# A change to a kernel

A Trainium2 kernel in Tile. Each change is traced through the code before it is run; then its result is given, and at the end why.

## The inputs

From the reference program:

~~~python
D_MODEL = 1024
BATCH = 1
SEQ = 256
DEPTH = 1
HEAD_DIM = 64
SB_HEADS = (D_MODEL // 2) // HEAD_DIM
DIFF_HEADS = (D_MODEL // 2) // (2 * HEAD_DIM)
SB_WIDTH = SB_HEADS * HEAD_DIM
DIFF_WIDTH = DIFF_HEADS * 2 * HEAD_DIM
MIX_WIDTH = SB_WIDTH + DIFF_WIDTH
IN_WIDTH = 3 * MIX_WIDTH
D_FF = -(-8 * D_MODEL // (3 * 256)) * 256
Q_BLOCK = 128
ROPE_THETA = 10000.0
NORM_EPS = 1e-6
SUBLN_EPS = 1e-5
DEPTH_2 = 2
N_Q_HEADS = 8
N_KV_HEADS = 2
Q_PER_KV = N_Q_HEADS // N_KV_HEADS
WINDOW = 128
ATTN_BLOCK = 128
ATTN_Q_WIDTH = N_Q_HEADS * HEAD_DIM
ATTN_KV_WIDTH = N_KV_HEADS * HEAD_DIM
N_RET_HEADS = 8
RET_KEY_DIM = 32
RET_VAL_DIM = 64
RET_CHUNK = 128
RET_QK_WIDTH = N_RET_HEADS * RET_KEY_DIM
RET_V_WIDTH = N_RET_HEADS * RET_VAL_DIM
D_FF_DENSE = 2816
N_EXPERTS = 8
TOP_K = 2
D_FF_EXPERT = 1408
N_DENSE_LAYERS = (DEPTH_2 + 1) // 2
N_MOE_LAYERS = DEPTH_2 // 2
IN_WIDTH_2 = sum(IN_SIZES)
DEEPNORM_ALPHA = (2 * DEPTH_2) ** 0.25
DEEPNORM_BETA = (8 * DEPTH_2) ** -0.25
def setup_inputs(seed=0):
    out = dict(first_inputs(seed))
    for name, value in second_inputs(seed + 1).items():
        if name != "x":
            out[name + "_2"] = value
    return out
def setup_inputs(seed=0):
    import zlib
    import numpy as np
    out = dict(_drawn_inputs(seed))
    spreads = {}
    factors = {'diff_q_norm_g': 4.317,
     'diff_k_norm_g': 5.42,
     'lambda_q1': 55.884,
     'lambda_k2': 2.822,
     'diff_subln_g': 4.792,
     'ffn_norm_g': 4.291,
     'ln_emb_g_2': 2.692,
     'ln_emb_b_2': 2.697,
     'b_gate_2': 52.355,
     'sink_logits_2': 61.75,
     'decay_fwd_2': 21.896,
     'decay_bwd_2': 22.016,
     'w_o_attn_2': 2.729,
     'router_b_2': 52.558}
    for name, (base, spread) in spreads.items():
        noise = np.random.default_rng([zlib.crc32(name.encode()), seed]).standard_normal(out[name].shape)
        drawn = base * np.exp(spread * noise) if base else spread * noise
        out[name] = jnp.asarray(drawn.astype(out[name].dtype))
    for name, factor in factors.items():
        out[name] = (out[name] * factor).astype(out[name].dtype)
    return out
~~~

## The kernel

This version passes the check below. Parts that the changes do not touch are left out, as marked.

~~~python
import math
from collections import deque
from itertools import cycle
from contextlib import ExitStack
import numpy as np
import concourse.bass as bass
import concourse.tile as tile
from concourse import mybir
from concourse._compat import with_exitstack
import concourse._compat as _compat
def _warn_once_fixed(msg, *args, **kwargs):
    kwargs.pop("level", None)
# ... lines 13 to 24 left out
P = 128
# ... lines 26 to 30 left out
NE = 8
NEG = -1.0e30
ALPHA = 4.0 ** 0.25
# ... lines 34 to 37 left out
PLACES = NE + 1 + MORE
KEEP = 3 * P
EXP_LN = "natural_log_exp_and_others"
YROW = [0] + [i * (P + 1) + 64 for i in range(1, NE)]
YROWS = YROW[-1] + P + 1
_C = {}
def _const_pack():
# ... lines 45 to 63 left out
    half = 32
    inv = (np.float32(10000.0) ** (-np.arange(half, dtype=np.float32) / np.float32(half))).astype(np.float32)
# ... lines 66 to 73 left out
    for n, a in cols.items():
# ... lines 75 to 77 left out
        arrs.append(a)
# ... lines 79 to 95 left out
class Weights:
    def __init__(self, b, plan):
        self.b, self.plan = b, plan
        self.pieces, self.where = [], []
        for i, (name, r0, kt, c0, n, perm, phase) in enumerate(plan or []):
            for k in range(0, kt, rows_of(n)):
                self.pieces.append((i, k, min(rows_of(n), kt - k), n, perm))
                self.where.append(phase)
# ... lines 104 to 108 left out
        self.raw, self.conv = {}, {}
# ... lines 110 to 113 left out
        self.arenas = [b.rawt]
        self.rp = 0, 0
        self.room = [max(1024, p[3]) for p in self.pieces]
        self.pos = {}
        self.at = 0
        self.dry = plan is None
        self.list = []
        self.ap = None
    def want(self, name, r0, kt, c0, n, perm=False):
        if self.dry:
            self.list.append((name, r0, kt, c0, n, perm, (self.b.nphase, self.b.extra, self.b.tail)))
            return [(min(rows_of(n), kt - k), Null(), Null()) for k in range(0, kt, rows_of(n))]
        out = []
        for k in range(0, kt, rows_of(n)):
# ... lines 128 to 131 left out
            h, l = self.conv.pop(self.used)
            out.append((kn, h, l))
# ... lines 134 to 137 left out
    def room_for(self):
        name, _, kt, _, n, _, _ = self.plan[self.nraw]
        m = kt * n if name[0][:3] == "moe" else 2048
        r, at = self.rp
        for _ in range(len(self.arenas) + 1):
            if at + m <= self.arenas[r].shape[-1]:
                break
            r, at = (r + 1) % len(self.arenas), 0
# ... lines 146 to 151 stand in the diff
        slot = self.room_for()
        self.rp = slot[0], slot[2]
        raw = self.arenas[slot[0]][:, slot[1]:slot[1] + kt * n].rearrange("p (k c) -> p k c", k=kt)
        w = self.ap(name)
        w = w[r0:r0 + kt * P, c0:c0 + n].rearrange("(k p) c -> p k c", p=P)
        step = 2 if i == 0 and len(self.plan) > 1 else kt
        for k in range(0, kt, step):
            self.b.nc.sync.dma_start(raw[:, k:k + step], w[:, k:k + step])
        self.raw[i] = raw, slot
        self.nraw += 1
    def convert(self):
# ... lines 163 to 166 left out
        src = self.raw[i][0][:, k:k + kn]
        if self.where[self.nconv] is None:
# ... lines 169 to 176 left out
        else:
            assert self.where[self.nconv] == self.b.nphase
            hi, lo = (self.b.tmp.tile([P, 2, 512], F32R, name="wx", tag="wx", bufs=2 * self.b.extra)
# ... lines 180 to 187 left out
        if perm:
            for j in range(kn):
                s = src[:, j].rearrange("p (g i d) -> p i g d", g=2, i=4)
                h, o = (v[:, j, :n].rearrange("p (i g d) -> p i g d", g=2, i=4) for v in (hi, lo))
                nc.scalar.activation(h, s, AF.Copy)
                nc.vector.tensor_sub(o, s, h)
        else:
            nc.scalar.activation(hi[:, :kn, :n], src, AF.Copy)
# ... lines 196 to 199 left out
        if not self.left[i]:
            self.raw.pop(i)
    def pump(self, first=False):
# ... lines 203 to 207 left out
        for _ in range(1 if self.nconv > self.used + 1 else 2):
# ... lines 209 to 212 left out
        while self.nraw < len(self.plan) and self.room_for():
            if self.b.place is None and isinstance(self.plan[self.nraw][0][1:][-1], str):
# ... lines 215 to 218 left out
        for _ in range(0 if self.dry else n):
            self.convert()
    def free(self):
        w = self.where[self.nconv]
        if w is not None and abs(w) != self.b.nphase:
# ... lines 224 to 226 left out
        if w is None:
# ... lines 228 to 232 left out
        at = self.at if self.at + m <= PIECES * 1024 else 0
        return at, at + m
    def clear(self, done):
        at, end = self.spot()
        return all(self.pos[i][1] <= at or self.pos[i][0] >= end
                   for i in range(done, self.nconv) if self.where[i] is None)
class Build:
    def __init__(self, tc, ctx, a, out, stop=None, start=None, plan=None):
        self.tc, self.nc, self.a, self.out = tc, tc.nc, a, out
        self.stop, self.start = stop, start
        pool = lambda name, bufs, **kw: ctx.enter_context(tc.tile_pool(name=name, bufs=bufs, **kw))
        self.const = pool("const", 1)
        self.rawt = pool("raw", 1).tile([P, RAW_BUFS * 2048], F32, name="raw")
# ... lines 246 to 254 left out
        self.W = Weights(self, plan)
        self.W.ap = self.weight
# ... lines 257 to 262 left out
    def weight(self, name):
        ap = self.a[name[0]]
        for i in name[1:]:
            if isinstance(i, str):
                if i not in self.regs:
                    t, j = self.place if i[0] == "p" else self.order, int(i[1:])
                    self.regs[i] = self.nc.sync.value_load(t[0:1, j:j + 1], min_val=0, max_val=NE - 1)
# ... lines 270 to 273 left out
    def phase(self, name, b4, b2, b1, extra=0, ahead=99, tail=0):
# ... lines 275 to 277 left out
        if self.tmp is not None:
            self.tmpcm.__exit__(None, None, None)
        self.tmpcm = self.tc.tile_pool(name=name, bufs=1, reuse_waits="tile")
        self.tmp = self.tmpcm.__enter__()
        self.nb = {"b4": b4, "b2": b2, "b1": b1}
    def spawn(self, g, delay=0):
        def late():
            for _ in range(delay):
                yield
            yield from g
        t = late()
        self.threads.append(t)
        return t
    def step(self):
        for t in list(self.threads):
            if next(t, "end") == "end":
# ... lines 294 to 314 left out
    def _b(self, shape, name, dt, tag, cap):
# ... lines 316 to 319 left out
        t = self.tmp.tile([P, cap], dt, name=name, tag=tag, bufs=self.nb[tag])
# ... lines 321 to 323 left out
    def b2(self, shape, name, dt=F32):
        return self._b(shape, name, dt, "b2", 512)
    def b1(self, shape, name, dt=F32):
        return self._b(shape, name, dt, "b1", 256)
    def vtile(self, name):
        return self.act.tile([P, D], F32, name=name, tag="vec", bufs=3)
# ... lines 330 to 335 left out
    def c(self, n, a=0, b=None):
# ... lines 337 to 339 left out
        return t[:, s + a:e if b is None else s + b]
    def xT_tiles(self, name="xT"):
        h = self.act.tile([P, KD, S], F32R, name=name + "h", tag="xTh", bufs=2)
        l = self.act.tile([P, KD, S], F32R, name=name + "l", tag="xTl", bufs=2)
        return h, l
    def nat_tiles(self, name):
        return [self.act.tile([P, D], F32, name=f"{name}{t}", tag="xnat", bufs=2) for t in range(2)]
# ... lines 347 to 357 left out
    def natural(self, name, c0, n, x, r0=0, kt=KD, k0=0, ps=None, start=True, stop=True, between=None,
                pieces=False, work=None):
        if ps is None:
# ... lines 361 to 421 left out
    def split(self, hi, lo, src, scale=None):
        nc = self.nc
        if scale is None:
            nc.scalar.activation(hi, src, AF.Copy)
            nc.vector.tensor_sub(lo, src, hi)
        else:
            nc.scalar.activation(hi, src, AF.Copy, scale=scale)
            nc.vector.scalar_tensor_tensor(lo, src, scale, hi, op0=OP.mult, op1=OP.subtract)
    def to_T(self, x, src, t, k0=0, nk=KD, scale=None, s0=0, late=None):
        ts = slice(t * P, (t + 1) * P)
        for g in range(0, nk, 4):
# ... lines 433 to 437 left out
            if late is None:
                self.split(hi, lo, ps, scale)
            else:
                self.nc.scalar.activation(hi, ps, AF.Copy)
                late.append(lambda a=(lo, ps, hi): self.nc.vector.tensor_sub(*a))
    def rstd(self, out, ms, eps, n=1):
        nc = self.nc
        nc.gpsimd.tensor_scalar(out, ms, eps, None, op0=OP.add)
        nc.gpsimd.tensor_tensor(out, out, self.mhalf[:, :n], op=OP.pow)
    def vec(self, src, name="vec", eng=None):
        t = self.vtile(name)
        (eng or self.nc.gpsimd).dma_start(t, src[None, :].to_broadcast([P, D]))
        return t
    def bcast(self, src, n, name):
        t = self.small.tile([P, n], F32, name=name, bufs=2)
        self.nc.gpsimd.dma_start(t, src[None, :].to_broadcast([P, n]))
        return t
    def rms_half(self, st, x, hf, dve=False):
        if hf == 0:
            st["ms"] = self.small.tile([P, 2], F32, name="ms")
            st["h"] = self.vtile("h")
        sl = slice(hf * 512, (hf + 1) * 512)
        if dve:
            self.nc.vector.scalar_tensor_tensor(st["h"][:, sl], x[:, sl], 1.0 / 1024.0, x[:, sl], op0=OP.mult,
                                                op1=OP.mult, accum_out=st["ms"][:, hf:hf + 1])
        else:
            self.nc.scalar.activation(st["h"][:, sl], x[:, sl], AF.Square, scale=1.0 / 32.0,
                                      accum_out=st["ms"][:, hf:hf + 1])
    def rms_apply(self, st, x, g):
        nc = self.nc
        ms, h = st["ms"], st["h"]
        rs = self.small.tile([P, 1], F32, name="rs")
        nc.gpsimd.tensor_scalar(rs, ms[:, 0:1], ms[:, 1:2], 1e-6, op0=OP.add, op1=OP.add)
        nc.gpsimd.tensor_tensor(rs, rs, self.mhalf[:, :1], op=OP.pow)
        for i in range(2):
            sl = slice(i * 512, (i + 1) * 512)
            nc.vector.scalar_tensor_tensor(h[:, sl], x[:, sl], rs, g[i] if isinstance(g, list) else g[:, sl],
                                           op0=OP.mult, op1=OP.mult)
        return h
    def ln_half(self, st, x, hf):
        if hf == 0:
            st["st"] = self.small.tile([P, 2, 6], F32, name="lnst")
        self.nc.vector.bn_stats(st["st"][:, hf], x[:, hf * 512:(hf + 1) * 512])
    def ln_stats(self, st):
        mv = self.small.tile([P, 2], F32, name="lnmv")
        self.nc.vector.bn_aggr(mv, st["st"])
        rs = self.small.tile([P, 1], F32, name="rs")
        self.rstd(rs, mv[:, 1:2], 1e-5)
        return mv, rs
    def ln_apply(self, st, x, g, b, o=None, store=None):
        nc = self.nc
        mv, rs = st["mv"] if "mv" in st else self.ln_stats(st)
        o = x if o is None else o
        for i in range(2):
            sl = slice(i * 512, (i + 1) * 512)
            nc.vector.scalar_tensor_tensor(o[:, sl], x[:, sl], mv[:, 0:1], g[:, sl], op0=OP.subtract, op1=OP.mult)
            nc.vector.scalar_tensor_tensor(o[:, sl], o[:, sl], rs, b[:, sl], op0=OP.mult, op1=OP.add)
            if store:
                store(sl, o[:, sl])
    def residual(self, x, scale, ln):
        vecs, st = [], [{}, {}]
        def finish(t, hf=None, ps=None):
            if t is None:
                if ln:
                    vecs.extend(self.vec(v) for v in ln)
                return
            if hf is None:
                if ln:
                    self.ln_apply(st[t], x[t], *vecs)
                return
            sl = slice(hf * 512, (hf + 1) * 512)
            if scale == 1.0:
                self.nc.vector.tensor_add(x[t][:, sl], x[t][:, sl], ps)
            else:
                self.nc.vector.scalar_tensor_tensor(x[t][:, sl], x[t][:, sl], scale, ps, op0=OP.mult, op1=OP.add)
            if ln:
                self.ln_half(st[t], x[t], hf)
        return finish
    def transition(self, gen, acc, finish, T):
        W = self.W
        for t, hf in gen:
            late = []
# ... lines 520 to 531 left out
        W.budget = 0 if T else None
    def setup(self):
# ... lines 534 to 537 left out
        for hf in range(2):
            sl = slice(hf * 512, (hf + 1) * 512)
# ... lines 540 to 586 left out
        for hf in range(2):
# ... lines 588 to 596 left out
    def swiglu_dense(self, xT, T, w1, w3, w2, finish, nextT):
# ... lines 598 to 605 left out
        acc = hT = None
        chunks = [(0, 512), (512, 512), (1024, 256)] + [(c, 512) for c in range(1280, DFF, 512)]
        for i, (c0, n) in enumerate(chunks):
# ... lines 609 to 621 left out
            if i:
# ... lines 623 to 625 left out
                if acc is None:
                    acc = self.accs()
# ... lines 628 to 667 left out
    def block1(self):
# ... lines 669 to 680 left out
        for t in range(2):
            st = {}
# ... lines 683 to 697 left out
        self.W.budget = 0
# ... lines 699 to 727 left out
        acc = self.accs()
        for _ in self.down(wo, acc, 0, 512, [v[:, 0:4] for v in mixT], True, False):
# ... lines 730 to 732 left out
        st, h2 = [{}, {}], {}
        xT2 = self.xT_tiles()
        def finish(t, hf=None, ps=None):
            if hf is None:
                h2[t] = self.rms_apply(st[t], x[t], g2)
                return
            sl = slice(hf * 512, (hf + 1) * 512)
            nc.vector.tensor_add(x[t][:, sl], x[t][:, sl], ps)
            self.rms_half(st[t], x[t], hf)
# ... lines 742 to 753 left out
        def T(t, late=None):
# ... lines 755 to 763 left out
        nc.scalar.activation(sq, ps, AF.Square, scale=0.125)
# ... lines 765 to 800 left out
        nc.scalar.activation(ab, ab, AF.Exp, scale=-1.0)
# ... lines 802 to 828 left out
        for _ in range(3 * t):
# ... lines 830 to 881 left out
        nc.scalar.activation(sq, o, AF.Square, scale=128.0 ** -0.5)
# ... lines 883 to 892 left out
    def log_sigmoid(self, x, shape, name):
# ... lines 894 to 896 left out
        nc.scalar.activation(e, e, AF.Exp, scale=-1.0)
# ... lines 898 to 901 left out
    def decays(self, l):
        lgs = []
        for nm in ("decay_bwd_2", "decay_fwd_2"):
# ... lines 905 to 907 left out
            lgs.append(lg)
            yield
        self.lgs = lgs
    def mixer(self, l, xT, T, finish, nextT):
# ... lines 912 to 917 left out
        tD = self.spawn(self.decays(l), 1)
# ... lines 919 to 923 left out
        for t in range(2):
            pv = ps[t].rearrange("p (h d) -> p h d", h=8)
            mu = self.small.tile([P, 8], F32, name="rvmu")
            nc.vector.tensor_reduce(mu, pv, axis=AX.X, op=OP.add)
# ... lines 928 to 930 left out
            rv.append(v)
# ... lines 932 to 934 left out
        for j in range(2):
            sl = slice(2 * j, 2 * j + 2)
            self.split(aq[0][up, sl], aq[2][up, sl], ps[j][up], 0.125)
            self.split(aq[2][dn, sl], aq[1][dn, sl], ps[j][dn], 0.125)
# ... lines 939 to 950 left out
        tw = [self.spawn(self.windowed(t, aq, ak, sink, yT), 1 + 2 * t) for t in range(2)]
# ... lines 952 to 956 left out
        nc.scalar.activation(self.av, tp, AF.Copy)
# ... lines 958 to 972 left out
        def ret_gate(i):
            d = "fb"[i]
            ps = self.natural(w, 1792 + 512 * i, 512, xT)
            for t in range(2):
                sg[d, t] = self.b2([512], "sg" + d)
                nc.scalar.activation(sg[d, t], ps[t], AF.Copy)
# ... lines 979 to 981 left out
        tr = self.spawn(self.retention(tD, rq, rk, rv, sg, yT), 1)
# ... lines 983 to 991 left out
        def gated(j, name, y):
            nc.scalar.activation(gate[j], gate[j], AF.Tanh, scale=0.5)
            ps = self.transposed((name, l), j % 2 * 512, 512, y, kt=4)
            for i in range(2):
                g = gate[j][:, 2 * i:2 * i + 2]
                nc.vector.scalar_tensor_tensor(g, g, 1.0, ps[i], op0=OP.add, op1=OP.mult)
        merge_gate(2)
        for hf in range(2):
# ... lines 1000 to 1003 left out
        for hf in range(2):
# ... lines 1005 to 1007 left out
            for i in range(2):
                nc.vector.tensor_add(cut(gate[hf], i), cut(gate[hf], i), cut(gate[2 + hf], i))
                nc.scalar.activation(cut(hi, i), cut(gate[hf], i), AF.Copy, scale=0.5)
# ... lines 1011 to 1013 left out
        acc = self.accs()
        for _ in self.down(("w_out_2", l), acc, 0, 512, [v[:, 0:4] for v in mT], True, False):
            pass
        finish(None)
        self.transition(self.down(("w_out_2", l), acc, 512, 512, [v[:, 4:8] for v in mT], False, True),
                        acc, finish, nextT)
    def beside(self, dst, src):
        self.nc.sync.dma_start(dst.bitcast(F32), src.bitcast(F32))
    def pairs(self, ps, scale, twice):
        nc = self.nc
        hi = self.b4([4, S], "rp", F32R)
        lo = self.b4([4, S], "rp", F32R) if twice else self.b2([2, S], "rp", F32R)
        hi, lo = ([v[:, 2 * i:2 * i + 2] for i in range(n)] for v, n in ((hi, 2), (lo, 1 + twice)))
        nc.scalar.activation(hi[0], ps, AF.Copy, scale=scale)
        nc.scalar.activation(hi[1], hi[0], AF.Copy)
        nc.vector.scalar_tensor_tensor(lo[0], ps, scale, hi[0], op0=OP.mult, op1=OP.subtract)
# ... lines 1030 to 1039 left out
    def windowed(self, t, aq, ak, sink, yT):
# ... lines 1041 to 1046 left out
        for g in range(2):
            e.append(self.b4([4, S], "we"))
            for i0 in range(0, 4, 2):
# ... lines 1050 to 1053 left out
                for i in range(2):
                    slope = 2.0 ** (-8.0 * (4 * g + i0 + i + 1) / 8.0)
                    nc.vector.scalar_tensor_tensor(e[g][:, i0 + i], dist, -slope, s[:, i],
                                                   op0=OP.mult, op1=OP.add)
# ... lines 1058 to 1090 left out
        for i in range(4):
# ... lines 1092 to 1097 left out
            nc.scalar.activation(pT, tp, AF.Copy)
# ... lines 1099 to 1105 left out
    def retention(self, tD, rq, rk, rv, sg, yT):
# ... lines 1107 to 1111 left out
        for hg in range(2):
# ... lines 1113 to 1124 left out
            for h4 in range(4):
# ... lines 1126 to 1128 left out
                for i, d in enumerate("bf"):
                    nc.scalar.activation(T[:, i], self.c("dist_" + d), AF.Exp, scale=self.lgs[i][:, h:h + 1])
# ... lines 1131 to 1146 left out
            tails.append(self.spawn(self.ret_tail(hg, y, sg, yT), 1))
        while any(t in self.threads for t in tails):
            yield
    def ret_tail(self, hg, y, sg, yT):
        nc = self.nc
        ns = []
        for t in range(2):
            sq = self.b2([8, 64], "rsq")
            yv = y[t].rearrange("p a b d -> p (a b) d")
            nc.scalar.activation(sq, yv, AF.Square, scale=0.125)
            ms = self.small.tile([P, 8], F32, name="rms_")
            nc.vector.tensor_reduce(ms, sq, axis=AX.X, op=OP.add)
            rs = self.small.tile([P, 8], F32, name="rrs")
            self.rstd(rs, ms, 1e-5, 8)
            ns.append((yv, rs))
# ... lines 1162 to 1171 left out
        sl = slice(hg * 256, (hg + 1) * 256)
        for t in range(2):
            nf = ns[t].rearrange("p (a b) d -> p a (b d)", a=2)
            for i, d in enumerate("fb"):
                nc.vector.tensor_mul(nf[:, i], nf[:, i], sg[d, t][:, sl])
            res.append(self.b1([256], "rres"))
# ... lines 1178 to 1183 left out
    def route_setup(self):
        nc, a = self.nc, self.a
        rw, self.rw = (self.small.tile([P, KD, n * NE], d, name="rw", tag=f"rw{n}", bufs=1)
                       for n, d in ((1, F32), (2, F32R)))
        nc.gpsimd.dma_start(rw, a["router_w_2"][0].rearrange("(k p) e -> p k e", p=P))
        self.split(self.rw[:, :, :NE], self.rw[:, :, NE:], rw)
        self.W.wide[("moe_w1_2", 0, 0), 0] = self.rw
        self.rb = self.bcast(a["router_b_2"][0], NE, "rb")
        r = self.small.tile([P, 33, NE], F32, name="route", bufs=1)
# ... lines 1193 to 1197 left out
    def route_top(self, t, ps):
        nc = self.nc
        iota8 = self.c("iota")[:, :NE]
        lg, v, fx, o1, o2, e = (self.rt[:, 6 + 6 * t + i] for i in range(6))
        nc.scalar.activation(lg, ps, AF.Copy)
# ... lines 1203 to 1212 left out
    def route_gate(self, t):
        nc = self.nc
        v, o1, o2, e = self.top[t]
        nc.scalar.activation(e[:, 1:2], e[:, 0:1], AF.Tanh, scale=0.5)
        for i, o in ((0, o1), (1, o2)):
            nc.gpsimd.tensor_scalar(e[:, 2 + i:3 + i], e[:, 1:2], i - 0.5, 0.5, op0=OP.mult, op1=OP.add)
            nc.gpsimd.tensor_scalar(o, o, e[:, 2 + i:3 + i], None, op0=OP.mult)
        nc.gpsimd.tensor_add(self.gate[:, t], o1, o2)
    def route_rank(self):
# ... lines 1222 to 1224 left out
        rp = self.bank([3, NE], "rk")
        k = dict(skip_group_check=True)
        before, ones = self.c("before"), self.c("ones")
        mm(rp[:, 0], before, sel[:, 0], start=True, stop=True, **k)
        mm(rp[:, 1], ones, sel[:, 0], start=False, stop=False, **k)
        mm(rp[:, 1], before, sel[:, 1], start=False, stop=True, **k)
        mm(rp[:, 2], ones, sel[:, 0], start=False, stop=False, **k)
        mm(rp[:, 2], ones, sel[:, 1], start=False, stop=True, **k)
        nc.vector.scalar_tensor_tensor(self.rank, rp[:, 0:2], 1.0, sel, op0=OP.add, op1=OP.mult)
        nc.vector.tensor_scalar(self.rank, self.rank, -1.0, None, op0=OP.add)
        nc.vector.tensor_copy(self.rt[:, 18], rp[:, 2])
    def route_places(self):
        nc = self.nc
        gp = nc.gpsimd
        iota8 = self.c("iota")[:, :NE]
        keep = lambda shape, name, dt=F32: self.small.tile(shape, dt, name=name, bufs=1)
        key, ks = self.rt[:, 19], self.rt[:, 20]
# ... lines 1242 to 1247 stand in the diff
        self.place = keep([P, NE], "place", I32)
        gp.tensor_copy(self.place, io)
        yield
        pf = self.rt[:, 21]
        gp.tensor_copy(pf, io)
        src = self.rt[:, 28:33]
        gp.tensor_copy(src[:, 0:4], self.rt[:, 0:4])
        gp.tensor_copy(src[:, 4], self.rt[:, 18])
        oh = keep([P, NE, NE], "oh")
        rows = lambda v: v[:, None].to_broadcast([P, NE, NE])
        nc.vector.tensor_tensor(oh, rows(iota8), pf[:, :, None].to_broadcast([P, NE, NE]), op=OP.is_equal)
# ... lines 1259 to 1264 left out
        for t in range(2):
            gp.tensor_scalar(pg[:, 5 + t], self.c("ones")[:, :PLACES], tok, float(t * P), op0=OP.mult, op1=OP.add)
        tmp = keep([P, NE, NE], "ptmp")
        for i in range(5):
            gp.tensor_mul(tmp, oh, rows(src[:, i]))
            nc.vector.tensor_reduce(pg[:, i, :NE], tmp, axis=AX.X, op=OP.add)
            yield
# ... lines 1272 to 1278 stand in the diff
        self.yrow = keep([P, 2, 2], "yrow", I32)
        for t in range(2):
            v, has = keep([P, NE], f"yv{t}"), keep([P, NE], f"yhas{t}")
            gp.tensor_scalar(v, self.prank[:, t, :NE], float(P), None, op0=OP.min)
            gp.tensor_scalar(v[:, 0:1], self.prank[:, t, 0:1], float(P + 64), None, op0=OP.min)
            gp.tensor_scalar(has, self.prank[:, t, :NE], 0.0, None, op0=OP.is_ge)
            gp.tensor_add(v, v, base)
            gp.tensor_mul(v, v, has)
            nc.vector.max(has, v)
            yield
            gp.tensor_scalar(self.yrow[:, t], has[:, 0:2], -1.0, None, op0=OP.add)
# ... lines 1290 to 1292 left out
        gp.tensor_sub(left, pg[:, 4, :NE], room)
        gp.tensor_scalar(left, left, 8.0, 7.0, op0=OP.mult, op1=OP.add)
        gp.tensor_sub(left, left, iota8)
        nc.vector.max(ks, left)
        io = keep([P, NE], "io2", mybir.dt.uint32)
# ... lines 1298 to 1302 left out
        nc.vector.tensor_reduce(no, ks, axis=AX.X, op=OP.add)
        self.order = keep([P, MORE + 1], "order", I32)
        gp.tensor_copy(self.order[:, MORE:], no)
        of = keep([P, MORE], "of")
        for i in range(2):
            gp.tensor_copy(src[:, i], pg[:, i, :NE])
            gp.tensor_sub(src[:, 2 + i], pg[:, 2 + i, :NE], room)
        gp.tensor_copy(src[:, 4], pf)
        for r in range(MORE):
            yield
            gp.tensor_scalar(left, iota8, o[:, r:r + 1], None, op0=OP.is_equal)
            gp.tensor_mul(tmp[:, 0:5], src, left[:, None].to_broadcast([P, 5, NE]))
            nc.vector.tensor_reduce(pg[:, 0:4, NE + 1 + r], tmp[:, 0:4], axis=AX.X, op=OP.add)
            nc.vector.tensor_reduce(of[:, r:r + 1], tmp[:, 4], axis=AX.X, op=OP.add)
        gp.tensor_copy(self.order[:, :MORE], of)
    def slots(self, rank, half=False):
        Pm = self.b1([2, P], "Pm")
        for t in range(2):
            self.nc.gpsimd.tensor_scalar(Pm[:, t], self.iota64 if half else self.c("iota"), rank[t], None,
                                         op0=OP.is_equal)
        return Pm
    def gather(self, x, rank, gate, out, half=False, Pm=None):
        nc = self.nc
        mm = nc.tensor.matmul
        first = Pm is not None
        if not first:
            Pm = self.slots(rank, half)
            yield
            yield
        xh, xl = self.xslot(), None if half else self.xslot()
        w = 64 if half else P
        for k0 in range(0, KD, 4):
# ... lines 1335 to 1342 left out
            self.split(xh[:, ks, :w], xh[:, ks, 64:] if half else xl[:, ks], ps)
            yield
        PT = self.b1([S], "PT", F32R)
        g = self.small.tile([P, 1], F32, name="gslot", bufs=3)
        out.append(((xh, xl), PT, g, half))
# ... lines 1348 to 1356 left out
        nc.scalar.activation(PT, tp.rearrange("p a b -> p (a b)"), AF.Copy)
    def fetch(self, j, out, slot, half=False, back=False):
        nc = self.nc
        mm = nc.tensor.matmul
        Pm = self.slots([self.prank[:, t, j:j + 1] for t in range(2)], half)
# ... lines 1362 to 1367 left out
        if back:
            PT = self.tmp.tile([P, S], F32R, name="PTb", tag="PTb", bufs=2)
# ... lines 1370 to 1373 left out
        g = self.small.tile([P, 1], F32, name="gback" if back else "gslot", bufs=2 if back else 3)
        ix = self.small.tile([P, 1], I32, name="islot", bufs=2)
        nc.vector.tensor_copy(ix, gp[:, 1:2])
        nc.vector.tensor_copy(g, gp[:, 0:1])
        if back:
            nc.scalar.activation(PT, tp.rearrange("p a b -> p (a b)"), AF.Copy)
        w = 64 if half else P
# ... lines 1381 to 1383 left out
        for _ in range(10):
            yield
        xh, xl = slot(), None if half else slot()
        for k0 in range(0, KD, 4):
# ... lines 1388 to 1392 left out
            self.split(xh[:, ks, :w], xh[:, ks, 64:] if half else xl[:, ks], ps)
        out.append(((xh, xl), PT, g, half))
    def rows_at(self, ix):
        return ix if self.W.dry else bass.IndirectOffsetOnAxis(ap=ix, axis=0)
    def mm_block(self, out, x, wh, wl, start, stop):
        if x[1] is None:
# ... lines 1399 to 1402 left out
    def turned(self, half, h, n, out):
        nc = self.nc
        nk = n // P
        if half:
# ... lines 1407 to 1418 left out
            out.extend((t[:, k].rearrange("p a b -> p (a b)"), None) for k in range(nk))
# ... lines 1420 to 1426 left out
        out.extend((th[:, k], tl[:, k]) for k in range(nk))
    def evict(self, half, p, r, m):
        r.append(self.b2([m], "sg"))
        self.nc.scalar.activation(r[0], p, AF.Copy if half else AF.Silu)
    def evict2(self, half, p, r, m):
        if half:
            r.append(self.b2([m], "su"))
            self.nc.scalar.activation(r[1], p, AF.Copy)
        else:
            self.nc.vector.tensor_mul(r[0], p, r[0])
    def back(self, half, g, p, r0, hf):
        nc = self.nc
        sl = slice(hf * 512, (hf + 1) * 512)
        y = self.b2([512], "y")
        nc.scalar.activation(y, p, AF.Copy, scale=g)
        if half:
            nc.scalar.dma_start(self.yd[r0:r0 + 64, sl], y[:64])
            nc.gpsimd.dma_start(self.yd[r0:r0 + 64, sl], y[64:], accum_op=OP.add)
        else:
            nc.scalar.dma_start(self.yd[r0:r0 + P, sl], y)
# ... lines 1447 to 1452 left out
    def whole(self, W, blk, w1, w3, w2, r0, fill, hT0=None):
        x, _, gate, half = blk
        c0 = FFE % 512 if hT0 else 0
        cols = [(c, min(512, FFE - c)) for c in range(c0, FFE, 512)]
        rate = 0.1 if half else 0.0
        def behind():
# ... lines 1459 to 1463 left out
            fill(rate)
        def rows(w, ps):
            for k in range(KD):
                (_, wh, wl), = W.want(w, k * P, 1, c0, FFE - c0)
                for p, (c, m) in zip(ps, cols):
                    self.mm_block(p, [v if v is None else v[:, k] for v in x], wh[:, 0, c - c0:c - c0 + m],
# ... lines 1470 to 1473 left out
        fill(1)
        h = [[] for _ in cols]
        for p, r, (_, m) in zip(ps, h, cols):
            self.evict(half, p, r, m)
        hT = []
        if hT0:
            th = hT0()
            hT = [tuple(v[:, k] for v in th) for k in range(c0 // P)]
        ps = [self.bank([m], "u") for _, m in cols]
# ... lines 1483 to 1489 stand in the diff
            for hf in range(2):
                sl = slice(hf * 512, (hf + 1) * 512)
                self.mm_block(acc[hf], hT[k], wh[:, 0, sl], wl[:, 0, sl], k == 0, k == FFE // P - 1)
            behind()
        self.pending.extend(lambda hf=hf: self.back(half, gate, acc[hf], r0, hf) for hf in range(2))
    def beside_experts(self, W, blks, w1, w3, w2, ys):
        cols = [(c, min(512, FFE - c)) for c in range(0, FFE, 512)]
        hT = [[] for _ in blks]
        def up(w, name, c, m):
            ps = [self.bank([m], name) for _ in blks]
            for k in range(0, KD, 2):
                (_, wh, wl), = W.want(w, k * P, 2, c, m)
                for (x, *_), p in zip(blks, ps):
                    for j in range(2):
                        self.mm_block(p, [v if v is None else v[:, k + j] for v in x], wh[:, j], wl[:, j],
                                      k + j == 0, k + j == KD - 1)
                W.done()
                self.tick(0)
                yield
            return ps
        def parts(p, i):
            yh, yl = self.b2([512], "yh", F32R), self.b2([512], "yl", F32R)
            g = blks[i][2]
            self.nc.scalar.activation(yh, p, AF.Copy, scale=g)
            self.nc.vector.scalar_tensor_tensor(yl, p, g, yh, op0=OP.mult, op1=OP.subtract)
            ys[-1][i] = yh, yl
        for c, m in cols:
            ps = yield from up(w1, "g", c, m)
            h = [[] for _ in blks]
            for (_, _, _, half), p, r in zip(blks, ps, h):
                self.evict(half, p, r, m)
            ps = yield from up(w3, "u", c, m)
            for blk, p, r, t in zip(blks, ps, h, hT):
# ... lines 1523 to 1526 left out
        for hf in range(2):
            acc = [self.bank([512], "eacc") for _ in blks]
            ys.append([None] * len(blks))
            def down(i, k, piece):
                kn, wh, wl = piece
                for j in range(kn):
                    self.mm_block(acc[i], hT[i][k + j], wh[:, j], wl[:, j], k + j == 0, k + j == n - 1)
# ... lines 1534 to 1536 left out
                for i in range(len(blks)):
                    down(i, k, piece)
                W.done()
                self.tick(0)
                yield
            if not hf:
                for i in range(len(blks)):
                    parts(acc[i], i)
                yield
        ks = range(last, n, 2)
        ps = [W.want(w2, k * P, min(2, n - k), 512, 512)[0] for k in ks]
        for i in reversed(range(len(blks))):
            for k, piece in zip(ks, ps):
                down(i, k, piece)
            parts(acc[i], i)
            yield
        W.done(len(ps))
    def expert(self, W, blks, w1, w3, w2, hT0=None, todo=()):
        nc = self.nc
        nb = len(blks)
        n = FFE % 512
        chunks = [(0, n)] + [(c, 512) for c in range(n, FFE, 512)]
        if not hT0:
            chunks = [(c, min(512, FFE - c)) for c in range(0, FFE, 512)]
        hT = []
        def mm(out, x, wh, wl, start, stop):
            if x[1] is None:
# ... lines 1564 to 1567 left out
        def up(w, c0, n, name, then=None):
            ps = [self.bank([n], name) for _ in blks]
            k0 = 0
            for g in range(0, KD, 4):
                for kn, wh, wl in W.want(w, g * P, 4, c0, n):
                    for i, (x, _, _, _) in enumerate(blks):
                        for k in range(kn):
                            kk = k0 + k
                            mm(ps[i], [v if v is None else v[:, kk] for v in x], wh[:, k], wl[:, k],
# ... lines 1577 to 1585 left out
        def turn(n):
            nk = n // P
            out = []
            for i in range(nb):
                if blks[i][3]:
# ... lines 1591 to 1600 left out
                    out.append([(t[:, k].rearrange("p a b -> p (a b)"), None) for k in range(nk)])
# ... lines 1602 to 1607 left out
                out.append([(th[:, k], tl[:, k]) for k in range(nk)])
            hT.append(out)
        def down(acc, hf, j):
# ... lines 1611 to 1613 left out
            if hf and j == len(chunks) - 1:
                for i in range(nb):
                    for p, (kn, wh, wl) in enumerate(ps_):
                        for k in range(kn):
                            kk = 2 * p + k
                            mm(acc[i], hT[j][i][kk], wh[:, k], wl[:, k], False, kk == n // P - 1)
# ... lines 1620 to 1623 left out
                    rows(acc, i)
                self.tick(kn / 4)
                return
            for kn, wh, wl in ps_:
                for i in range(nb):
                    for k in range(kn):
                        kk = c0 // P + k0 + k
                        mm(acc[i], hT[j][i][k0 + k], wh[:, k], wl[:, k], kk == 0, kk == FFE // P - 1)
                k0 += kn
                W.done()
                if j == len(chunks) - 1 and k0 == n // P:
                    for i in range(nb):
                        rows(acc, i)
                self.tick(nb * kn / 4)
        def rows(acc, i):
            yh, yl = self.b2([512], "yh", F32R), self.b2([512], "yl", F32R)
            g = blks[i][2]
            nc.scalar.activation(yh, acc[i], AF.Copy, scale=g)
            nc.vector.scalar_tensor_tensor(yl, acc[i], g, yh, op0=OP.mult, op1=OP.subtract)
            ys.append((yh, yl))
        h = None
        for j, (c0, n) in enumerate(chunks):
# ... lines 1646 to 1648 left out
            for v, blk in zip(up(w1, c0, n, "g"), blks):
                s.append([self.b2([n], "sg")])
                nc.scalar.activation(s[-1][0], v, AF.Copy if blk[3] else AF.Silu)
            if h:
                turn(chunks[j - 1][1])
            elif hT0:
                hT.append([[tuple(v[:, k] for v in p) for k in range(chunks[0][1] // P)] for p in [hT0()]])
# ... lines 1656 to 1658 left out
            def mul(ps):
                for v, r, blk in zip(ps, h, blks):
                    if blk[3]:
                        r.append(self.b2([n], "su"))
                        nc.scalar.activation(r[1], v, AF.Copy)
# ... lines 1664 to 1666 left out
        ys = []
        for hf in range(2):
            acc = [self.bank([512], "eacc") for _ in blks]
            for j in range(len(chunks)):
                down(acc, hf, j)
                if hf == 0 and j == 0:
                    turn(n)
                if hf == 1 and j == 0:
                    yield ys
        yield ys
    def combine(self, t, hf, blks, ys, comb, first, last):
        if first:
            comb[t][hf] = self.bank([512], "comb")
        for i, (_, PT, _, _) in enumerate(blks):
            for j, part in enumerate(ys[i]):
                self.nc.tensor.matmul(comb[t][hf], PT[:, t * P:(t + 1) * P], part,
                                      start=(first and i == 0 and j == 0),
                                      stop=(last and i == len(blks) - 1 and j == 1), skip_group_check=True)
    def moe(self, x, xT, T):
        nc, a = self.nc, self.a
        self.phase("moe", 0, 22, 5)
        self.W.arenas.append(self.cpack[:, :2048])
        names = ("moe_w1_2", "moe_w3_2", "moe_w2_2")
        columns = lambda v, j: [v[:, t, j:j + 1] for t in range(2)]
        order = [4, 1, 5, 2, 6, 3]
        self.iota64, self.ident2 = (self.tmp.tile([P, n], F32, name="half", tag=f"half{n}", bufs=1)
                                    for n in (P, 64))
        for i in range(2):
            nc.gpsimd.tensor_copy(self.iota64[:, i * 64:(i + 1) * 64], self.c("iota")[:, :64])
        nc.gpsimd.tensor_add(self.ident2, self.ident[:, :64], self.ident[:, 64:])
        xs = [v[:, :, i * P:(i + 1) * P] for v in self.xT_tiles("xg") for i in range(2)]
        xs += [self.tmp.tile([P, KD, P], F32R, name="xs", tag=f"xs{i}", bufs=1) for i in range(2)]
        xs, big = cycle(xs[:3]), cycle(xs[3:])
        self.xslot = lambda: next(xs)
        got, Pm = [], []
        def route():
            self.route_rank()
            Pm.append(self.slots(columns(self.rank, 0)))
            for t in range(2):
                self.route_gate(t)
            self.W.budget = None
            yield
            self.spawn(self.route_places())
            yield from self.gather(x, None, columns(self.gate, 0), got, Pm=Pm[0])
# ... lines 1711 to 1714 left out
                nc.gpsimd.dma_start(self.xd[t * P:(t + 1) * P], x[t])
        n0 = FFE % 512
        g = [self.bank([n0 + NE], "nat") for _ in range(2)]
        self.natural((names[0], 0, 0), 0, n0, xT, ps=g, between=between)
        self.route_top(1, g[1][:, n0:])
        self.spawn(route())
        hs = [self.b2([n0], "sg") for _ in range(2)]
        for t in range(2):
# ... lines 1723 to 1729 stand in the diff
        for t in range(2):
            nc.vector.tensor_mul(hs[t], u[t], hs[t])
        def hT0():
            n = n0 // P
            hT = (self.b2([n, P], "hTh", F32R), self.b2([n, P], "hTl", F32R))
            ps = self.bank([n, P], "hg")
            for k in range(n):
                for t in range(2):
# ... lines 1738 to 1741 left out
        blk = {0: got[0]}
        comb, st = [[None, None], [None, None]], [{}, {}]
        halves = [(t, hf) for t in range(2) for hf in range(2)]
        def add(t, hf):
            sl = slice(hf * 512, (hf + 1) * 512)
            nc.vector.tensor_add(x2[t][:, sl], x2[t][:, sl], comb[t][hf])
        def late(js, got, slot, delay=0):
            while not self.placed:
                yield
            for _ in range(delay):
                yield
            gens = [self.fetch(j, got, slot, half=3 <= j <= NE, back=j in (0, NE)) for j in js]
            while gens:
                gens = [v for v in gens if next(v, "end") != "end"]
                yield
# ... lines 1757 to 1763 stand in the diff
            if v == "hold":
                hold.append(1)
            return v != "end"
        def fill(n):
            if not side and mine and tb not in self.threads:
                side.append(self.beside_experts(self.W, mine, *[(n, 0, "p0") for n in names], ys))
            credit[0] = min(credit[0] + n, 2.0)
            while side and not hold and credit[0] >= 1:
# ... lines 1772 to 1780 stand in the diff
            if i + 1 < len(order):
                tg = self.spawn(late(order[i + 1:i + 2], gots[i + 1], self.xslot))
            self.whole(self.W, gots[i][0], *[(n, 0, f"p{j}") for n in names], YROW[j], fill)
        while not hold:
            if self.pending:
                self.pending.popleft()()
# ... lines 1787 to 1793 stand in the diff
            for i in range(2):
                nc.gpsimd.indirect_dma_start(
                    out=(x2, outs)[i][t], out_offset=None, in_=self.yd[:, :],
                    in_offset=self.rows_at(self.yrow[:, t, i:i + 1]),
                    **({} if i else {"compute_op": OP.add}))
        def first_half():
            for hf in range(2):
                sl = slice(hf * 512, (hf + 1) * 512)
                for t in range(2):
                    nc.vector.tensor_add(x2[t][:, sl], x2[t][:, sl], outs[t][:, sl])
            for t in range(2):
                add(t, 0)
                self.ln_half(st[t], x2[t], 0)
        n = 0
        while beside():
            n += 1
            if n == 8:
                for t in range(2):
# ... lines 1812 to 1828 stand in the diff
            def further(r):
                with self.tc.If(nover > r):
                    got = []
                    j = NE + 1 + r
                    for _ in self.gather(x, columns(self.prank, j), columns(self.pgate, j), got):
# ... lines 1834 to 1849 stand in the diff
        x = self.x
        ln = lambda n, l: [a[f"{n}_{v}_2"][l] for v in "gb"]
        if self.start:
            self.nextx(x)
            if self.start == "b1":
                vecs = [self.vec(a[f"ln_emb_{v}_2"]) for v in "gb"]
                for t in range(2):
                    st = {}
                    for i in range(2):
                        self.ln_half(st, x[t], i)
                    self.ln_apply(st, x[t], *vecs)
            self.nextT(0)
        for l in range(2):
# ... lines 1863 to 1865 left out
            else:
# ... lines 1867 to 1869 left out
                self.mixer(l, xT, T, self.residual(x, ALPHA, ln("ln1", l)), None if stop else self.nextT)
# ... lines 1871 to 1873 left out
            if l == 0:
                stop = self.stop == f"out{l}"
                self.nextx(x)
                self.swiglu_dense(xT, T, ("ffn_w1_2", 0), ("ffn_w3_2", 0), ("ffn_w2_2", 0),
                                  self.residual(x, ALPHA, ln("ln2", l)), None if stop else self.nextT)
# ... lines 1879 to 1884 left out
    def store(self):
        for t in range(2 if self.x else 0):
            for hf in range(2):
                sl = slice(hf * 512, (hf + 1) * 512)
                self.nc.sync.dma_start(self.out[0, t * P:(t + 1) * P, sl], self.x[t][:, sl])
        self.tmpcm.__exit__(None, None, None)
    def run(self):
# ... lines 1892 to 1906 left out
def weight_plan(**kw):
    n = Null()
    b = Build(n, n, n, n, **kw)
    b.run()
    return b.W.list
@with_exitstack
def program(ctx, tc, a, out, **kw):
    Build(tc, ctx, a, out, plan=weight_plan(**kw), **kw).run()
# ... lines 1915 to 1933 left out
~~~

## The check

Each version is built for the chip and then run in the instruction-level simulator with its race detector on. The run must end, and the outputs must be finite and agree with the reference within bounds. A version can fail by a data race, a semaphore race, a deadlock, NaN or inf, wrong values, a read of memory that it has not written, or a refusal by the build. The simulator fills memory that was never written with NaN and refuses most reads of bytes that still belong to an earlier tile. Tile gives a tile its slot at its first write; tiles of one tag take their slots in the order in which the code first writes them, while other ready work may be reordered; a deadlock over slots is found when the kernel is built.

## Change 1, to the kernel above

~~~diff
--- before.py
+++ after.py
@@ -146,6 +146,10 @@
         if any(v[0] == r and v[1] < at + m and at < v[2] for _, v in self.raw.values()):
             return None
         return r, at, at + m
+    def drop(self):
+        self.arenas.pop()
+        if self.rp[0] == len(self.arenas):
+            self.rp = 0, 0
     def load(self):
         i = self.nraw
         name, r0, kt, c0, n, _, _ = self.plan[i]
@@ -1242,6 +1246,8 @@
         gp.tensor_scalar(key, self.rt[:, 18], 8.0, 7.0, op0=OP.mult, op1=OP.add)
         gp.tensor_sub(key, key, iota8)
         gp.memset(key[:, 0:1], -1.0)
+        for _ in range(2):
+            yield
         nc.vector.max(ks, key)
         io = keep([P, NE], "io", mybir.dt.uint32)
         nc.vector.max_index(io, ks, key)
@@ -1272,7 +1278,8 @@
         gp.tensor_copy(pg[:, 0:2, NE], pg[:, 0:2, 0])
         gp.tensor_scalar(pg[:, 2:4, NE], pg[:, 2:4, 0], -128.0, None, op0=OP.add)
         self.placed = True
-        yield
+        for _ in range(60):
+            yield
         base = keep([P, NE], "ybase")
         gp.tensor_scalar(base, iota8, float(P + 1), 65.0, op0=OP.mult, op1=OP.add)
         gp.memset(base[:, 0:1], 1.0)
@@ -1483,7 +1490,7 @@
         rows(w3, ps)
         fill(1)
         for _ in self.turns(blk, ps, h, [m for _, m in cols], hT):
-            fill(0.45)
+            fill(0.5 if half else 0.3)
         acc = [self.bank([512], "eacc") for _ in range(2)]
         for k in range(FFE // P):
             (_, wh, wl), = W.want(w2, k * P, 1, 0, D)
@@ -1723,7 +1730,7 @@
             nc.scalar.activation(hs[t], g[t][:, :n0], AF.Silu)
         u = self.natural((names[1], 0, 0), 0, n0, xT, work=0.5)
         raw = [self.act.tile([P, 2048], F32, name="rawt", tag=tag, bufs=2) for tag in ("xTh", "xTl")]
-        self.W.arenas.append(raw[0])
+        self.W.arenas.extend(raw)
         x2 = [raw[1][:, t * D:(t + 1) * D] for t in range(2)]
         while not got:
             self.tick()
@@ -1757,7 +1764,7 @@
         gots = [[] for _ in order]
         mine, ys = [], []
         tg = self.spawn(late(order[:1], gots[0], self.xslot))
-        tb = self.spawn(late([0, NE], mine, lambda: next(big), 8))
+        tb = self.spawn(late([0, NE], mine, lambda: next(big), 16))
         side, credit, hold = [], [0.0], []
         def beside():
             v = next(side[0], "end")
@@ -1772,9 +1779,13 @@
                 credit[0] -= 1
                 beside()
         self.whole(self.W, blk[0], *[(n, 0, 0) for n in names], YROW[NE - 1], fill, hT0=hT0)
-        for t in range(2):
-            nc.scalar.activation(x2[t], x[t], AF.Copy, scale=ALPHA)
         for i, j in enumerate(order):
+            if i == len(order) - 2:
+                self.W.drop()
+            if i == len(order) - 1:
+                for t in range(2):
+                    nc.scalar.activation(x2[t], x[t], AF.Copy, scale=ALPHA)
+                g, b = (self.vec(a[f"ln2_{v}_2"][1]) for v in "gb")
             while tg in self.threads:
                 self.tick(0)
                 self.step()
@@ -1787,7 +1798,6 @@
             beside()
         while self.pending:
             self.pending.popleft()()
-        g, b = (self.vec(a[f"ln2_{v}_2"][1]) for v in "gb")
         out = self.act.tile([P, 2048], F32, name="ln", tag="xTh", bufs=2)
         outs = [out[:, t * D:(t + 1) * D] for t in range(2)]
         for t in range(2):
@@ -1812,17 +1822,6 @@
                     self.combine(t, 0, mine, ys[0], comb, True, True)
             if n == 11:
                 first_half()
-        for t in range(2):
-            self.combine(t, 1, mine, ys[1], comb, True, True)
-            add(t, 1)
-            self.ln_half(st[t], x2[t], 1)
-        def finish():
-            for t in range(2):
-                st[t]["mv"] = self.ln_stats(st[t])
-            for t in range(2):
-                self.ln_apply(st[t], x2[t], g, b, outs[t],
-                              lambda sl, v: nc.sync.dma_start(self.out[0, t * P:(t + 1) * P, sl], v))
-        finish()
         if not self.W.dry:
             nover = nc.values_load(self.order[0:1, MORE:MORE + 1], min_val=0, max_val=MORE)
             self.xslot = lambda: next(big)
@@ -1834,16 +1833,24 @@
                         pass
                     run = self.expert(Immediate(self), got, *[(n, 0, f"o{r}") for n in names])
                     for _ in range(3):
-                        ys = next(run)
+                        more = next(run)
                     for t, hf in halves:
-                        self.combine(t, hf, got, ys[hf:hf + 1], comb, True, True)
+                        self.combine(t, hf, got, more[hf:hf + 1], comb, True, True)
                         add(t, hf)
-                        nc.vector.bn_stats(st[t]["st"][:, hf], x2[t][:, hf * 512:(hf + 1) * 512])
+                        if hf == 0:
+                            nc.vector.bn_stats(st[t]["st"][:, 0], x2[t][:, :512])
                     if r + 1 < MORE:
                         further(r + 1)
-                    if r == 0:
-                        finish()
             further(0)
+        for t in range(2):
+            self.combine(t, 1, mine, ys[1], comb, True, True)
+            add(t, 1)
+            self.ln_half(st[t], x2[t], 1)
+        for t in range(2):
+            st[t]["mv"] = self.ln_stats(st[t])
+        for t in range(2):
+            self.ln_apply(st[t], x2[t], g, b, outs[t],
+                          lambda sl, v: nc.sync.dma_start(self.out[0, t * P:(t + 1) * P, sl], v))
         self.x = None
     def block2(self):
         nc, a = self.nc, self.a
~~~

### Trace

1. The hunks in order.
 - `drop()`: pops the last arena and resets `rp` if it pointed there.
 - `route_places`: two yields before `nc.vector.max(ks, key)`, and 60 yields instead of one after `self.placed = True`.
 - `whole`: the `turns` fill rate becomes 0.5 or 0.3.
 - `arenas.extend(raw)`: `raw[1]` (tag `xTl`, 2048 columns) also receives weights. `x2` is a view of `raw[1]`.
 - `late([0, NE], ...)`: delay 8 becomes 16.
 - `drop()` runs at i=4. The `x2` copy and the two `vec` loads (tag `vec`, 3 slots) run at i=5.
 - Tail: combine, add and stats of half 1 and the single `ln_apply` move behind `further(0)`. Inside the If, `ys` becomes `more`, only half 0 gets new `bn_stats`, and `finish()` goes.

2. Arena indices. The list starts as `[b.rawt]`, `cpack[:, :2048]` is appended, and `extend(raw)` makes four: 0 rawt, 1 cpack, 2 `raw[0]`, 3 `raw[1]`. `drop()` leaves three, and `if self.rp[0] == len(self.arenas)` catches rp index 3. `room_for` then starts at (0, 0) and still tests every entry of `self.raw` for overlap, so the reset cannot overwrite a waiting piece. In the dry build `raw` is still a Python list of two, so `extend` and `pop` work there too.

3. Can a weight still lie unconverted in `raw[1]` when `x2` is written? If its `convert` were traced after the copy, it would read residual data. `order` has six entries, so `drop()` runs at i=4 and the copy at i=5, with one `whole` between them. That `whole` wants 8 pieces for w1, 8 for w3 and 11 for w2 (FFE/P = 1408/128 = 11), 27 in all, plus side pieces. Loads and conversions advance through one plan in order, by `nraw` and `nconv`. A w1 or w3 piece takes 1*1408 columns, so `raw[1]` holds one. A w2 piece takes 1024, so it holds two.

4. Everything loaded at the drop is a run of consecutive plan entries. The pieces in `raw[1]` must be within the lookahead of all arenas. Arenas 1 to 3 hold at most 6 pieces of 1024; rawt holds 2 per 2048 columns. `RAW_BUFS` is not printed, but it would have to be 11 or more (88 KiB a partition) for the lookahead to pass 27 entries with all pieces at 1024 columns. With pieces of 1408 it is shorter. After the drop no new load can pick index 3. All its pieces are converted by the end of `whole` at i=4. This closes subject to that unseen constant.

5. Order between engines for those bytes. The writer is `nc.sync.dma_start(raw[:, k:k + step], ...)`; the readers are the ACT copy and the vector subtraction of `convert`. The new writer is `nc.scalar.activation(x2[t], x[t], AF.Copy, scale=ALPHA)`. All go through the tile `raw[1]`, whose access history gives the waits on the DMA and on both readers. The source `x` is in `xnat` and is still needed by the overflow `gather`, so nothing takes it earlier. The first use of `x2` after the copy is the indirect DMA with `compute_op: OP.add`. The Trainium skill's DMA page warns that an accumulating DMA must wait for earlier accesses of the same bytes. Here the wait comes from the tile dependency on the copy, which is traced before the gather.

6. Slots of `xTl`, two. The tiles are the mixer's xT low part, `xg` low and `raw[1]`. `raw[1]` is now first written earlier, by a load. Its arena is added after `u = self.natural(..., xT, ...)`, which is the last use of xT. Whether it or `xg` low is written first, one gets the unused slot and the other xT's. Both then live to the end (`big` starts with `xs[3]`, in `xg` low): two tiles, two slots. For `xTh`, `out` needs the slot of `xg` high, which serves `xs[0]` and `xs[1]`. The last of these reads is in the final `whole`, before `out` is written. Closed.

7. `vec` loads at i=5. `g` was the bank list read by the Silu; that read and `whole(... hT0=hT0)` come before the rebinding. The later printed uses of `g, b` are in `ln_apply`. Two of three `vec` slots are taken and no other vtile is printed within the phase. Closed.

8. Do `yrow` and `order` exist in time? After `placed`, `route_places` needs about 60 yields, a few for yrow, and MORE for order. `fetch` contains `for _ in range(10): yield` plus one yield after `slots` is possible, and six such fetches run one after another, each awaited by `while tg in self.threads: ... self.step()`. That alone gives about 60 steps. Each of the seven `whole` calls adds some 27 `behind()` calls, and the side experts call `self.tick(0)` on nearly every piece. The total is far above what is needed even if few of them step. `yrow` is read only after the final loop and `pending`, and `order` first at `nc.values_load`. The p weights need `place`, which is written before `placed`. Scratch `rt` 19 to 21 and 28 to 32 does not meet `route_top`, which uses 6 to 17. Closed.

9. Delay 16 and the fill rates. Side experts start when `mine` exists and `tb` has ended. Sixteen steps fit easily before the last `whole`, so `side[0]` exists in `while not hold`. Credit stays capped at 2.0. The dry build follows the same counts, so plan and use agree.

10. The If now runs with `ys[1]` still live: 2 blocks times (yh, yl) = 4 of the 22 `b2` slots. The overflow expert has one full block: three chunks. hT is at most 6 tiles, `sg` about 2, ys 4, so 12, and 16 in total. Releases return slots to a free pool, so a held tile does not block others. PT of `mine` for back fetches is in its own tag `PTb` (2), its gate in `gback`. The overflow `gather` uses `b1` for PT and Pm, so it does not displace them. `xslot` moves to `big`, whose old contents were last read by the side experts.

11. Arithmetic of the tail. Half 0: `first_half` adds outs and comb and takes stats; each overflow expert adds its part and rewrites `st[:, 0]`. Half 1: `first_half` already added `outs`, overflow adds its part, then `mine` and `ln_half(..., 1)` after the If. `ln_half` makes a new tile only for hf == 0, so half 1 goes into the same `lnst`. `ln_stats` reads both halves after the final add. With the If skipped, `st[:, 0]` is valid from `first_half`. Nested `further(r + 1)` follows the same path. `more` does not shadow the outer `ys`, and `comb[t][1]` is opened with start=True in each `combine`. Every output row is stored once.

12. What remains is slot pressure under the shifted interleaving and the unseen lookahead constant. The riskiest new access is the copy into `x2` over bytes that held weights. It is closed by `self.W.drop()` one whole expert earlier, with 27 pieces consumed in plan order. No fault was found on any printed line; the forecast is that the version passes.

Verdict before the run: it passes the check (chance of passing: 82 in 100).

### Result

The version deadlocked.

~~~text
DeadlockException: Deadlock detected!
Tile sg_11778 (needed by I-11698, BassTileConditionalBlock from kernel.py::1829) is waiting for a slot of tag 'b2' of pool 'moe' (bufs=22); only 4 of that tag's slots are held (by yh_11667, yh_11680, yl_11668, yl_11681), but this control-flow block can't start until as many are free as its body uses.
If the tiles on a line above must be live at the same time, raise bufs= for their tag or give some of them another tag.
  line 1937, in kernel: with tile.TileContext(nc) as tc:
~~~

## Trying a fix

The message says the conditional block needs `b2` slots for `sg_11778`; of 22, only four are held, by two `yh` and two `yl`. These are `ys[1]`, one pair per block in `mine`. Their last readers, the `combine(t, 1, mine, ys[1], ...)` calls, now stand behind `further(0)`, so the block waits for readers behind it. Step 10 compared peak live tiles; the block instead needs all its slots free before it starts. With 18 free, it needs more than 18. One `expert` likely writes 13 (three `sg`, six `hT`, four `ys`), and nested `further(r + 1)` likely adds more. A repair must read out `ys[1]` before the If. Raising `bufs` would cost SBUF; moving `combine` and `add` keeps the single normalization last.

~~~diff
--- before.py
+++ after.py
@@ -1823,4 +1823,7 @@
             if n == 11:
                 first_half()
+        for t in range(2):
+            self.combine(t, 1, mine, ys[1], comb, True, True)
+            add(t, 1)
         if not self.W.dry:
             nover = nc.values_load(self.order[0:1, MORE:MORE + 1], min_val=0, max_val=MORE)
@@ -1844,6 +1847,4 @@
             further(0)
         for t in range(2):
-            self.combine(t, 1, mine, ys[1], comb, True, True)
-            add(t, 1)
             self.ln_half(st[t], x2[t], 1)
         for t in range(2):
~~~

Both `combine` calls now precede the If, so the four `yh` and `yl` slots can be released before it, as in the passing kernel. The `comb` banks are drained by `add` there too. Half 1 statistics still follow every overflow addition, so both paths normalize final values. No tile is added. The remaining risk is a second fault that the deadlock hid, such as the arena in `raw[1]` or tiles held across the If in another tag. Chance of passing: 84 in 100.

The patched version passed the check.

The run confirms that reading `ys[1]` out before the If removes the deadlock; the patched version was not run on a chip. Reading it out there is not the only repair, as the try's "must" has it: the message also names more `bufs` or another tag. It does not confirm the 13 tiles or the nested share, which the try guessed from left-out lines of `turn` and the unprinted `MORE`. The patch cures the fault, giving up only the move of the half 1 `combine` and `add`; its statistics and the single `ln_apply` stay last.

## Why change 1 failed

Before the change, both half 1 combines stood ahead of `further(0)`, so their slots could be released before the block had to start.

On a chip. The build stops while the instructions are being ordered, so no program exists and nothing reaches a chip.

The trace in hindsight. Step 10 went wrong. It counted the four held tiles correctly, then closed with "Releases return slots to a free pool, so a held tile does not block others" and "16 in total". That assumes a slot-by-slot wait inside the body and counts peak liveness in a single expert, without the nested `further(r + 1)` bodies.

The code has `with self.tc.If(nover > r):` around the whole expert, so no instruction outside the block can run between those of its body to free a slot that the body needs. Asking what is still live at the `If`, and which instruction frees it, points to the combine that the change wrote below `further(0)`; the patched version puts it back above.

Step 12 named slot pressure as a remaining risk but rested on the same assumption.

To carry over. When pool tiles that the body of a `tc.If` does not use stay held across it, as when a change moves their last reader from before it to after it, count for each tag the slots they hold and compare the rest with the number of that tag's tiles that the whole body uses (at most `bufs`), nested blocks included, not with its peak of live tiles, because the block cannot start while the rest is fewer.
